# A change to a kernel

A Trainium2 kernel in raw Bass. Each change is traced through the code before it is run; then its result is given, and at the end why.

## The inputs

From the reference program:

~~~python
D_MODEL = 1024
BATCH = 1
SEQ = 256
DEPTH = 2
N_A = DEPTH // 2
PLE_DIM = 256
NORM_EPS = 1e-6
L2_EPS = 1e-6
GDN_QK_HEADS = 8
GDN_V_HEADS = 16
GDN_HEAD_DIM = 128
GDN_CONV = 4
GDN_CHUNK = 64
GDN_QK_W = GDN_QK_HEADS * GDN_HEAD_DIM
GDN_V_W = GDN_V_HEADS * GDN_HEAD_DIM
GDN_CONV_W = 2 * GDN_QK_W + GDN_V_W
GDN_IN_W = GDN_CONV_W + GDN_V_W + 2 * GDN_V_HEADS
NSA_HEADS = 16
NSA_GROUPS = 4
NSA_HEAD_DIM = 64
NSA_REP = NSA_HEADS // NSA_GROUPS
CMP_BLOCK = 32
CMP_STRIDE = 16
CMP_HIDDEN = 256
SEL_BLOCK = 64
SEL_TOPK = 16
WINDOW = 512
Q_BLOCK = 128
FORCED_SCORE = 1e4
NSA_Q_W = NSA_HEADS * NSA_HEAD_DIM
NSA_QG_W = NSA_Q_W + 3 * NSA_HEADS
NSA_KV_W = 6 * NSA_GROUPS * NSA_HEAD_DIM
FFN_HIDDEN = ((8 * D_MODEL + 3 * 256 - 1) // (3 * 256)) * 256
kernel_name = "yoco_gdn_nsa_hybrid"
_drawn_inputs = setup_inputs
def setup_inputs(seed: int = 0) -> dict:
    key = jax.random.key(seed)
    ks = jax.random.split(key, 24)
    f32 = jnp.float32
    n_b = DEPTH - N_A
    def nrm(k, shape, fan_in):
        return jax.random.normal(k, shape, f32) * (fan_in ** -0.5)
    def gain(k, shape):
        return 1.0 + 0.05 * jax.random.normal(k, shape, f32)
    dt = jnp.exp(jax.random.uniform(ks[10], (N_A, GDN_V_HEADS), f32, math.log(1e-3), math.log(1e-1)))
    return {
        "x": jax.random.normal(ks[0], (BATCH, SEQ, D_MODEL), f32),
        "p": jax.random.normal(ks[1], (DEPTH, BATCH, SEQ, PLE_DIM), f32),
        "mix_pre_norm": gain(ks[2], (DEPTH, D_MODEL)),
        "mix_post_norm": gain(ks[3], (DEPTH, D_MODEL)),
        "ffn_pre_norm": gain(ks[4], (DEPTH, D_MODEL)),
        "ffn_post_norm": gain(ks[5], (DEPTH, D_MODEL)),
        "gdn_w_in": nrm(ks[6], (N_A, D_MODEL, GDN_IN_W), D_MODEL),
        "gdn_conv_w": nrm(ks[7], (N_A, GDN_CONV, GDN_CONV_W), GDN_CONV),
        "gdn_a_log": jnp.log(jax.random.uniform(ks[8], (N_A, GDN_V_HEADS), f32, 1.0, 16.0)),
        "gdn_dt_bias": dt + jnp.log(-jnp.expm1(-dt)),
        "gdn_o_norm": gain(ks[9], (N_A, GDN_HEAD_DIM)),
        "gdn_w_out": nrm(ks[11], (N_A, GDN_V_W, D_MODEL), GDN_V_W),
        "kv_norm": gain(ks[12], (D_MODEL,)),
        "kv_w": nrm(ks[13], (D_MODEL, NSA_KV_W), D_MODEL),
        "cmp_pos": 0.1 * jax.random.normal(ks[14], (2, CMP_BLOCK, NSA_HEAD_DIM), f32),
        "cmp_w1": nrm(ks[15], (2, CMP_BLOCK * NSA_HEAD_DIM, CMP_HIDDEN), CMP_BLOCK * NSA_HEAD_DIM),
        "cmp_w2": nrm(ks[16], (2, CMP_HIDDEN, NSA_HEAD_DIM), CMP_HIDDEN),
        "nsa_w_qg": nrm(ks[17], (n_b, D_MODEL, NSA_QG_W), D_MODEL),
        "nsa_w_o": nrm(ks[18], (n_b, NSA_Q_W, D_MODEL), NSA_Q_W),
        "ffn_w_in": nrm(ks[19], (DEPTH, D_MODEL, 2 * FFN_HIDDEN), D_MODEL),
        "ffn_w_out": nrm(ks[20], (DEPTH, FFN_HIDDEN, D_MODEL), FFN_HIDDEN),
        "ple_w_in": nrm(ks[21], (DEPTH, PLE_DIM, D_MODEL), PLE_DIM),
        "ple_w_gate": nrm(ks[22], (DEPTH, D_MODEL, D_MODEL), D_MODEL),
    }
def setup_inputs(seed=0):
    import zlib
    import numpy as np
    out = dict(_drawn_inputs(seed))
    spreads = {}
    factors = {}
    for name, (base, spread) in spreads.items():
        noise = np.random.default_rng([zlib.crc32(name.encode()), seed]).standard_normal(out[name].shape)
        drawn = base * np.exp(spread * noise) if base else spread * noise
        out[name] = __import__('jax').numpy.asarray(drawn.astype(out[name].dtype))
    for name, factor in factors.items():
        out[name] = (out[name] * factor).astype(out[name].dtype)
    return out
~~~

## The kernel

This version passes the check below. Parts that the changes do not touch are left out, as marked.

~~~python
from contextlib import ExitStack
import concourse.bass as bass
from concourse import mybir
P = 128
T = 256
TT = T // P
DM = 1024
KD = DM // P
HK, HV, HD = 8, 16, 128
CONVW = (2 * HK + HV) * HD
FFN = 2816
KF = FFN // P
NH, NG, ND = 16, 4, 64
NR = NH // NG
# ... lines 15 to 54 left out
def build(nc, x, p, mix_pre_norm, mix_post_norm, ffn_pre_norm, ffn_post_norm, gdn_w_in, gdn_conv_w, gdn_a_log,
          gdn_dt_bias, gdn_o_norm, gdn_w_out, kv_norm, kv_w, cmp_pos, cmp_w1, cmp_w2, nsa_w_qg, nsa_w_o,
          ffn_w_in, ffn_w_out, ple_w_in, ple_w_gate, out):
    with ExitStack() as ctx:
        def sb(name, shape, dt=F32):
            return ctx.enter_context(nc.sbuf_tensor(name, shape, dt))
        def sem(name):
            return ctx.enter_context(nc.semaphore(name))
# ... lines 63 to 84 left out
        ident = sb("ident", [P, P])
# ... lines 86 to 105 left out
        gates = sb("gates", [P, TT, 3 * NH])
# ... lines 107 to 117 left out
        cst = sb("cmp_stats", [P, 3, TT * NH])
# ... lines 119 to 128 left out
                    n *= v
                v = base[:, used[0]:used[0] + n]
                used[0] += n
                assert used[0] <= base.shape[1], used[0]
                names = "abcde"[:len(shape)]
                return v.rearrange(f"p ({' '.join(names)}) -> p {' '.join(names)}", **dict(zip(names, shape))) \
                    if len(shape) > 1 else v
            return take
        ar = views(gdn[:, 8192:])
        rows = ar(P)
        crows = ar(P)
        wba = ar(KD, 2 * HV)
        wgt = ar(KD, 3 * NH)
        ar = views(gdn)
        dA = ar(2, 4, P)
        dQ = ar(2, 4, P)
        eq = ar(4, P)
        gtri = ar(2, 4, P)
        W = ar(2, 4, P)
        TTp = ar(2, 2, P)
        ktok = ar(2, 2, P)
        yb = ar(2, 2, P)
        bv = ar(2, 4, P)
        Ss = ar(4, P)
        vn = ar(2, 4, P)
        osb = ar(2, 4, P)
        zs = ar(TT, 4, P)
        ar = views(scrf)
        osq = ar(4, P)
        Ap = ar(2, 8, 64)
        Wp = ar(2, 2, P)
        acc = views(gdn[:, 10752:])(4, 2, T)
        xn = y
        qkvf = qkvT[:, :, :].rearrange("p a b -> p (a b)")
        pw1 = qkvf.rearrange("p (v c n) -> p v c n", v=2, c=16)
        ar = views(scrf[:, 2048:4096])
        sil = ar(2, TT, T)
        hdn = ar(2, TT, T)
        ar = views(gdn[:, 4096:])
        kdup = ar(2, NG, T)
        vtk = ar(TT, 2, T)
        ckv = ar(2, 2, T)
        ablk = ar(2, 16, 61)
        hid = ar(2, 2, 60)
        vrep = ar(NG, ND)
        cb = ar(2, 2)
# ... lines 175 to 180 stand in the diff
        vz = ar(NG, NR, ND)
        pr0 = ar(2, 2, 2, P)
        pr1 = ar(2, 2, 2, T)
        pts = ar(2, 2, 2, 3, P)
        ps = ctx.enter_context(nc.psum_tensor("ps", [P, 8, 512], F32))
        def bank(b, *shape):
            n = 1
            for v in shape:
                n *= v
            v = ps[:, b, 0:n]
            names = "abcd"[:len(shape)]
            return v.rearrange(f"p ({' '.join(names)}) -> p {' '.join(names)}", **dict(zip(names, shape))) \
                if len(shape) > 1 else v
        def over(ap, axis, n):
            shape = list(ap.shape)
            shape.insert(axis, n)
            return ap.unsqueeze(axis).to_broadcast(shape)
        def gain(col, k):
            return vecs[:, col + k:col + k + 1]
        MIXPRE, MIXPOST, FFNPRE, FFNPOST, KVN, ONORM, POS = (0, 8), (16, 24), (32, 40), (48, 56), 64, 72, 96
        landed = [sem("landed0"), sem("landed1")]
        ring = landed + [sem(f"ring{i}") for i in range(2, RING)]
        S = {}
        for name in ("wt_act wt_dve hi_done lo_done hi_first lo_first unit_done x_in x_in1 w_first vec0_in vec_in small_in gain_in "
                     "cst_pool cst_dve mixg_ps mixg_sb xn_act xn_dve xt_ps h_ready "
                     "h_sq sq_ready root_done rpost_done xhi_done xlo_done vec_ps vec_sb pre_root rcol_done rb_ps rpre_done "
                     "res_ps res_sb ss_b fin_ps tr_ps ht_ps g_ps ple_m kv_ps v_sb kv_sb q_sb tk_ps tk_sb ba_ps ba_dve ba_act "
                     "tap_done conv_dve conv_extra conv_done silu_done l2_sq sum_ps sum_sb sumt_ps l2_dve l2_root cum_ps cum_act cum_dve "
                     "gtri_done kq_ps dA_ps dA_ex dQ_ps dQ_ex eq_ps eq_ex a_sb qk_sb qdec_sb kt_ps ktok_sb vt_ps bv_sb w_init "
                     "y_ps y_sb t_ps t_sb ap_sb wp_sb zq_hi zq_lo hi_half wq_hi mk_dve p0_act mx0_dve z_ps w_upd u_ps vn_sb fv_sb s_ps s_sb ks_ps r1_sb o_ps o_sb o_sq on_dve on_root on_rec ot_sb "
                     "ot_ps ohi_done olo_done zs_sb "
                     "sg_done hid_done fhi_done flo_done pt_ps phi_done plo_done sgm_done "
                     "ablk_act ablk_dve pts_act w1_in hid_ps hb_sb hid_sb kc_ps kc_sb "
                     "gt_ps gt_dve gt_done cs_ps cs_dve cs_act pct_ps pct_sb fx_dve "
                     "sc_ps mx_dve p_act rl_dve pw_dve ptr_ps av_ps ahi alo out_st").split():
            S[name] = sem(name)
        def block_copies(copy, v, done, between=None):
            for par in range(2):
                if par and between:
                    between()
                for e in range(2):
                    src = ckv[64 * e:64 * e + 64, v].rearrange("p t (n c r) -> p c t n r", c=8, r=2)[:, :, :, :, par]
                    dst = ablk[64 * par:64 * par + 64, v, :, 0:60].rearrange("p c (t e n) -> p c t e n", t=2, e=2)
                    for half in range(2):
                        for t in range(2):
                            last = copy(dst[:, 8 * half:8 * half + 8, t, e, :], src[:, :, t, half:half + NC], *cargs(v))
                        last.then_inc(done, 1)
            copy(ablk[:, v, :, 60], vecs[:, POS + 16 * v:POS + 16 * v + 16], *cargs(v)).then_inc(done, 1)
        def cargs(v):
            return (ACT.Copy,) if v == 0 else ()
# ... lines 231 to 271 left out
        def _(sp):
            def halves(q, dst, src, n):
                for e in range(2):
                    part = slice(0, n // 2) if e == 0 else slice(n // 2, n)
# ... lines 276 to 309 left out
            for u in range(1, 2 * PAIRS["qkv"]):
# ... lines 311 to 313 left out
                for part in (slice(0, 4), slice(4, 8)):
# ... lines 315 to 344 left out
        def _(pool):
# ... lines 346 to 369 left out
            sel(ident[:, :], ident[:, :], ALU.not_equal, 1.0, 0, [[-1, P]], 1)
# ... lines 371 to 373 left out
            sel(identb[:, :], ident[:, :], ALU.is_ge, 0.0, 0, [[0, P]], 0)
# ... lines 375 to 388 left out
            for part in range(8):
                pool.wait_ge(S["unit_done"], U0["fin0"] + 2 * part + 2)
                pool.dma_start(pw1[:, part // 4, 4 * (part % 4):4 * (part % 4) + 4, :],
# ... lines 392 to 396 left out
        def _(pe):
            mm = nc.tensor.matmul
            def transpose(o, i):
                return nc.tensor.transpose(o, i, ident[:, :])
            def unit_products(q, b, xh, xl, tile, k, start, stop):
                o, col = bank(b, 2, T)[:, tile, :], k * UW + tile * P
                mm(o, whi[:, q, col:col + P], xh(k), start=start, stop=False, skip_group_check=True)
                mm(o, whi[:, q, col:col + P], xl(k), start=False, stop=False, skip_group_check=True)
                return mm(o, wlo[:, q, col:col + P], xh(k), start=False, stop=stop, skip_group_check=True)
# ... lines 406 to 411 left out
            def token_products(q, n, b, xs, a, kk, k0, first, end):
                hi, lo = xs(k0 + kk, a)
                o, w_h, w_l = bank(b, NW), whi[:, q, kk * NW:(kk + 1) * NW], wlo[:, q, kk * NW:(kk + 1) * NW]
                mm(o, hi, w_h, start=first and kk == 0, stop=False, skip_group_check=True)
                mm(o, hi, w_l, start=False, stop=False, skip_group_check=True)
                return mm(o, lo, w_h, start=False, stop=end and kk == n - 1, skip_group_check=True)
# ... lines 418 to 444 left out
            def token(a):
                return slice(a * P, (a + 1) * P)
# ... lines 447 to 473 left out
            def logit_rows(c0, n, b, hi_k, lo_k):
                o, cols = ps[0:n, b, 0:T], slice(c0, c0 + n)
                for k in range(KD):
                    mm(o, wtok[:, 0, k, cols], hi_k(k), start=k == 0, stop=False)
                    mm(o, wtok[:, 0, k, cols], lo_k(k), start=False, stop=False)
                    last = mm(o, wtok[:, 1, k, cols], hi_k(k), start=False, stop=k == KD - 1)
                last.then_inc(S["tk_ps"], 1)
            def logit_cols(n, b, count, done):
                pe.wait_ge(S["tk_sb"], count)
                for a in range(TT):
                    last = nc.tensor.transpose(bank(b, TT, n)[:, a, :], tkr[0:n, a * P:(a + 1) * P], ident[0:n, 0:n])
# ... lines 485 to 487 left out
            nc.tensor.transpose(bank(0, 16), rows[0:16, :], ident[0:16, 0:16]).then_inc(S["mixg_ps"], 1)
# ... lines 489 to 496 left out
            def rstd_rows(n, b):
                pe.wait_ge(S["rcol_done"], n)
                for a in range(TT):
                    last = mm(bank(b, TT, P)[:, a, :], rcol[:, a:a + 1].to_broadcast([P, P]), ident[:, :], start=True,
                              stop=True)
                last.then_inc(S["rb_ps"], 1)
            def head_sums(u):
                pe.wait_ge(S["l2_sq"], u + 1)
                for tile in range(2):
                    n = 2 * u + tile
                    last = mm(ps[0:16, 0, 0:T], selt[:, 15 - n:31 - n], scr[:, n, :], start=n == 0, stop=n == 15,
                              skip_group_check=True)
# ... lines 509 to 522 left out
            for u in range(1, 2 * PAIRS["qkv"]):
# ... lines 524 to 534 left out
                if u == 11:
                    pe.wait_ge(S["sum_sb"], 1)
                    for a in range(TT):
                        last = nc.tensor.transpose(bank(4, TT, 16)[:, a, :], tkr[0:16, token(a)], ident[0:16, 0:16])
# ... lines 539 to 542 left out
            mm(bank(6, 2, 32)[:, 0, :], tri_le[:, :], gflat, start=True, stop=True)
            mm(bank(6, 2, 32)[:, 1, :], tri_gt[:, :], gflat, start=True, stop=True).then_inc(S["cum_ps"], 1)
            def decay_rows(j, c):
# ... lines 546 to 549 left out
                mm(o, identb[:, :], over(causb[:, :], 1, 4), start=True, stop=False, skip_group_check=True)
                for n in range(4):
                    last = mm(o[:, n, :], gtri[:, c, n, :], tri_gt[:, :], start=False, stop=n == 3, skip_group_check=True)
                last.then_inc(S["dA_ps"], 1)
            def delta(j):
                def keys(c):
# ... lines 556 to 561 left out
                    for i in range(2):
                        k_, q_ = qkvT[:, HK + 2 * j + i, token(c)], qkvT[:, 2 * j + i, token(c)]
                        mm(bank(2 + c, 4, P)[:, i, :], k_, k_, start=True, stop=True)
                        last = mm(bank(2 + c, 4, P)[:, 2 + i, :], k_, q_, start=True, stop=True)
# ... lines 566 to 582 left out
                def y_products(v, c):
# ... lines 584 to 590 left out
                    for n in range(2):
                        pair = slice(2 * n, 2 * n + 2)
                        r = odd(W[:, c, pair, :], b) if v else odd(over(ident[:, :], 1, 2), b)
# ... lines 594 to 597 left out
                        last = mm(bank((4, 0)[c], 2, P)[:, n, :], a_, r, start=True, stop=True)
# ... lines 599 to 606 left out
                def z_products(v, c):
# ... lines 608 to 612 left out
                    for n in range(2):
                        last = mm(bank(2 + c, 2, P)[:, n, :], TTp[:, c, n, :] if v else even0[:, :], yb[:, c, n, :],
# ... lines 615 to 644 left out
                mm(bank(1, 4, P), ones[:, :], gtri[:, 1], start=True, stop=True).then_inc(S["eq_ps"], 1)
# ... lines 646 to 658 left out
                for n in range(4):
                    last = mm(bank(4, 4, P)[:, n, :], W[:, 0, n, :], bv[:, 0, n, :], start=True, stop=True)
# ... lines 661 to 664 left out
                for n in range(4):
                    last = mm(bank(2, 4, P)[:, n, :], ktok[:, 0, n // 2, :], bv[:, 0, n, :], start=True, stop=True)
# ... lines 667 to 670 left out
                for n in range(4):
                    last = mm(bank(4, 4, P)[:, n, :], qkvT[:, HK + 2 * j + n // 2, P:T], Ss[:, n, :], start=True, stop=True)
                last.then_inc(S["ks_ps"], 1)
                for n in range(4):
                    last = mm(bank(1, 4, P)[:, n, :], dQ[:, 0, n, :], vn[:, 0, n, :], start=True, stop=True)
# ... lines 676 to 680 left out
                for n in range(4):
                    last = mm(bank(2, 4, P)[:, n, :], W[:, 1, n, :], bv[:, 1, n, :], start=True, stop=True)
                last.then_inc(S["u_ps"], 1)
                pe.wait_ge(S["qdec_sb"], j + 1)
                for n in range(4):
                    mm(bank(3, 4, P)[:, n, :], eq[:, n, :], Ss[:, n, :], start=n == 0, stop=False, skip_group_check=True)
# ... lines 687 to 689 left out
                for n in range(4):
                    last = mm(bank(3, 4, P)[:, n, :], dQ[:, 1, n, :], vn[:, 1, n, :], start=False, stop=n == 3,
                              skip_group_check=True)
# ... lines 693 to 710 left out
            def ffn_and_ple(layer):
# ... lines 712 to 754 left out
                post_stage(fout_, FOUT_K, ((2, 3), (0, 1)), hidden_tok,
                           lambda k: pe.wait_ge(S["flo_done"], blocks + k // 2 + 1) if k % 2 == 0 else None, after_first)
                def gate_spot(k, a):
                    return bank((2, 0)[a] + k // 4, 4, P)[:, k % 4, :]
                pe.wait_ge(S["plo_done"], layer + 1)
                for u in range(2):
                    pe.wait_ge(S["lo_done"], U0[pin_] + u + 1)
                    for c in range(2):
                        for a in range(TT):
                            o, s, col = bank(4 + 2 * c + a, NW), place(pin_, u), u * DM + c * NW
                            mm(o, phl[:, u, token(a)], whi[:, s, col:col + NW], start=u == 0, stop=False, skip_group_check=True)
                            mm(o, phl[:, u, token(a)], wlo[:, s, col:col + NW], start=False, stop=False, skip_group_check=True)
                            last = mm(o, phl[:, 2 + u, token(a)], whi[:, s, col:col + NW], start=False, stop=u == 1,
                                      skip_group_check=True)
                    last.then_inc(S["unit_done"], 1)
                    turned_rows(u, hb + 4, gate_spot)
                g0 = x0 + 16
                for c in range(2):
                    for u in range(2):
                        pe.wait_ge(S["lo_done"], U0[gate_] + 2 * c + u + 1)
                        if u == 0:
                            pe.wait_ge(S["xlo_done"], g0 + (2, 4)[c])
                        unit_by_token(place(gate_, u), 4, ((2, 3), (0, 1))[c], x_tok, 4 * u, u == 0, u == 1, "g_ps" if u else None,
                                      (lambda k, a: pe.wait_ge(S["xlo_done"], g0 + 2 * a + u + 1)) if c == 0 else None)
                        if layer == 0 and (c, u) == (1, 0):
                            shared_turned(0)
            def shared_turned(c):
                pe.wait_ge(S["h_ready"], 8 + 2 * c + 2)
                for a in range(TT):
                    for k in range(4 * c, 4 * c + 4):
                        last = transpose(bank(4 + 2 * c + k % 2, 2, T)[:, k // 2 - 2 * c, token(a)], h[:, a, k * P:(k + 1) * P])
                last.then_inc(S["ht_ps"], 1)
            ffn_and_ple(0)
            pe.wait_ge(S["lo_done"], U0["kv"] + 1)
            unit_by_token(place("kv", 0), 4, (2, 3), big_tok8, 0, True, False, None,
                          lambda k, a: pe.wait_ge(S["xlo_done"], 28 + k + 1), lambda: shared_turned(1))
            pe.wait_ge(S["lo_done"], U0["kv"] + 2)
            unit_by_token(place("kv", 1), 4, (2, 3), big_tok8, 4, False, True, "kv_ps",
                          lambda k, a: pe.wait_ge(S["xlo_done"], 28 + k + 1))
            rstd_rows(3, 1)
            for u in range(2, 6):
                if u == 3:
                    pe.wait_ge(S["rpre_done"], 2)
                if u > 3:
                    pe.wait_ge(S["v_sb"], u - 3)
                stage_unit("kv", u % 2, bighi, biglo8, u // 2, u - 2)
            pe.wait_ge(S["w1_in"], 128)
# ... lines 802 to 814 stand in the diff
            logit_cols(3 * NH, 7, 2, S["gt_ps"])
            pe.wait_ge(S["hid_sb"], 4)
            for e in range(2):
                last = mm(bank(6, 60), w2k[:, e].rearrange("p d n -> p (d n)"), hid[:, 0, e, :], start=e == 0, stop=e == 1)
            last.then_inc(S["kc_ps"], 1)
            pe.wait_ge(S["gt_dve"], 2)
            for gr in range(NG):
                for e in range(2):
                    last = mm(ps[0:60, 7, gr * ND:(gr + 1) * ND],
                              hrep[:, gr, e, :], w2v[:, e, :], start=e == 0, stop=e == 1)
            last.then_inc(S["kc_ps"], 1)
            def cmp_scores(hf, b):
                for a in range(TT):
                    for m in range(4):
                        last = mm(bank(b, TT, 4, 2 * NC)[:, a, m, :], qT[:, 4 * hf + m, token(a)],
                                  kcz[:, 2 * hf + m // 2].rearrange("p e n -> p (e n)"), start=True, stop=True)
                last.then_inc(S["cs_ps"], 1)
            def cmp_turned(hf, b):
                pe.wait_ge(S["cs_dve"], 9 * hf + 9)
                for gg in range(2):
                    for a in range(TT):
                        last = transpose(bank(b, 2, T)[0:60, gg, token(a)],
                                         cs[:, hf, a, NR * gg:NR * gg + NR, :].rearrange("p h n -> p (h n)"))
                last.then_inc(S["pct_ps"], 1)
            halves = (slice(0, 64), slice(64, 128))
            def scores(p, t):
                g = p // 2
                if p:
                    pe.wait_ge(S["p_act" if t else "p0_act"], 2 * p)
                o = [bank(2 + 2 * e, 2, T) if t else bank(3 + 2 * e, 2, P) for e in range(2)]
                for b in range(2):
                    for e in range(2):
                        mm(o[e][:, b, :], qT[halves[e], p, token(t)], kdup[halves[e], b, g, 0:(t + 1) * P], start=b == 0,
                           stop=False, skip_group_check=True)
                for half in range(2):
                    for e in range(2):
                        last = mm(o[e][:, :, t * P:(t + 1) * P], maskh[halves[e], 0, half, :],
                                  over(maskh[halves[e], 1, half, :], 1, 2), start=False, stop=half == 1, skip_group_check=True)
                        if half:
                            last.then_inc(S["sc_ps"], 1)
            def turned(p, e):
                for b in range(2):
                    pe.wait_ge(S["pw_dve"], 4 * p + 2 * e + b + 1)
                    if p or e:
                        pe.wait_ge(S["pts_act"], 4 * p + 2 * e + b - 1)
                    if p == 0 and b == 0:
# ... lines 861 to 868 left out
            def output(p):
# ... lines 870 to 878 left out
                o = [ps[halves[e], par, 0:T] for e in range(2)]
                for b in range(2):
                    vb = [vtk[:, s, b, ND * g:ND * g + ND] for s in range(2)]
                    for e in range(2):
                        mm(o[e], vb[0], pts[:, par, e, b, 0:2, :].rearrange("p s q -> p (s q)"), start=b == 0, stop=False,
                           skip_group_check=True)
                    for e in range(2):
                        mm(o[e][:, P:T], vb[1], pts[:, par, e, b, 2, :], start=False, stop=False, skip_group_check=True)
                for e in range(2):
                    last = mm(o[e], vz[:, g, 2 * par + e, :], pct[:, g, :], start=False, stop=True, skip_group_check=True)
# ... lines 889 to 928 left out
        def _(act):
# ... lines 930 to 934 left out
            def split(stage, q, i=0):
# ... lines 936 to 948 left out
                A(whi[:, place(stage, q), c0:c0 + n], ring_raw(u) if stage == "qkv" else raw[:, q, 0:n],
                  ACT.Copy).then_inc(S["hi_done"], 1)
            def split_halves(stage, q):
                act.wait_ge(landed[q], 16 * U0[stage] + 16 + 16 * q - RING_OFF)
                act.wait_ge(S["unit_done"], U0[stage] + q - 1)
                for part, done in ((slice(0, 2 * NW), "hi_half"), (slice(2 * NW, 4 * NW), "hi_done")):
                    A(whi[:, place(stage, q), part], raw[:, q, part], ACT.Copy).then_inc(S[done], 1)
            act.wait_ge(S["cst_dve"], 1)
            act.dma_start(rows[0:16], mix_pre_norm.rearrange("a (k p) -> (a k) p", p=P)).then_inc(S["vec0_in"], 16)
            def pre_norm(n, ready):
# ... lines 959 to 963 left out
                A(rcol[:, :], ssq[:, 2, :], ACT.Sqrt, bias=epsc[:, 0:1], scale=1.0 / DM).then_inc(S["pre_root"], 1)
            def x_item(n, dst, src, scale=None):
                if n >= 2:
                    act.wait_ge(S["xlo_done"], n - 1)
                if scale is None:
                    A(dst, src, ACT.Copy).then_inc(S["xhi_done"], 1)
                else:
                    A(dst, src, ACT.Copy, scale=scale).then_inc(S["xhi_done"], 1)
            def root(n, a):
                act.wait_ge(S["ss_b"], n + 1)
                act.wait_ge(S["sq_ready"], 4 * n + 2 + a + 1)
                A(rpost[:, a:a + 1], ssq[:, 1, a:a + 1], ACT.Sqrt, bias=wbias[:, a:a + 1],
# ... lines 976 to 1008 left out
            A(rcol[:, :], ssq[:, 2, :], ACT.Sqrt, bias=epsc[:, 0:1], scale=1.0 / DM).then_inc(S["pre_root"], 1)
            act.wait_ge(S["rcol_done"], 1)
            A(xn[:, 0, :], h[:, 0, :], ACT.Copy, scale=rcol[:, 0:1]).then_inc(S["xn_act"], 1)
            act.wait_ge(S["mixg_sb"], 1)
            for k in range(KD):
                act.wait_ge(S["xt_ps"], k + 1)
                A(xhi[:, k, :], bank((k + 1) % 8, T), ACT.Copy, scale=mixg[:, k:k + 1]).then_inc(S["xhi_done"], 1)
                if k == 1:
                    act.wait_ge(S["w_first"], 16)
                    A(whi[:, 0, 0:4 * UW], raw[:, 0, 0:4 * UW], ACT.Copy).then_inc(S["hi_first"], 1)
                if k == 3:
                    act.wait_ge(landed[0], 16)
                    A(whi[:, 0, 4 * UW:], raw[:, 0, 4 * UW:], ACT.Copy).then_inc(S["hi_done"], 1)
            split("qkv", 1)
            table(ACT.Silu)
            def taps(u):
# ... lines 1025 to 1029 left out
                for n in range(2):
                    A(acc[:, u % 4, n, :], bank(QKV_BANKS[u % 4], 2, T)[:, n, :], ACT.Copy,
                      scale=cw[:, 3, 2 * u + n:2 * u + n + 1]).then_inc(S["tap_done"], 1)
            def silu_qkv(u):
                act.wait_ge(S["conv_done"], u + 1)
                A(qkvT[:, 2 * u:2 * u + 2, :], acc[:, u % 4], ACT.Silu).then_inc(S["silu_done"], 1)
# ... lines 1036 to 1038 left out
            for u in range(14):
# ... lines 1040 to 1043 left out
                if u == 3:
                    act.wait_ge(S["small_in"], 16 * 9)
                    A(wtok[:, 0, :, 0:2 * HV], wba, ACT.Copy).then_inc(S["wt_act"], 1)
                    A(wtok[:, 0, :, 2 * HV:], wgt, ACT.Copy).then_inc(S["wt_act"], 1)
                if u == 11:
# ... lines 1049 to 1052 left out
                    table(ACT.Silu)
# ... lines 1054 to 1056 left out
            def quarter(u, part):
# ... lines 1058 to 1061 left out
                c4 = slice(part * 512, (part + 1) * 512)
                A(whi[:, q, c4], raw[:, q, c4], ACT.Copy).then_inc(S["hi_done" if part == 3 else "zq_hi"], 1)
# ... lines 1064 to 1073 left out
            def delta(j):
                def turned(v, c):
                    act.wait_ge(S["t_ps"], 12 * j + 2 * (v - 1) + c + 1)
                    A(TTp[:, c], bank((5, 1)[c], 2, P), ACT.Copy).then_inc(S["t_sb"], 1)
                def w_packed(v, c):
                    act.wait_ge(S["w_upd"], 14 * j + 2 * (v - 1) + c + 1)
                    act.wait_ge(S["w_init"], 2 * j + c + 1)
                    A(Wp[:, c].rearrange("p n (h i) -> p (n h) i", i=64).rearrange("p h (m b) -> p h m b", b=1 << v),
                      even(W[:, c], 1 << v), ACT.Copy).then_inc(S["wp_sb"], 1)
                def a_packed(v):
# ... lines 1084 to 1087 left out
                    A(Ap[:, v % 2].rearrange("p h (m b) -> p h m b", b=1 << v),
                      even(dA.rearrange("p c h i -> p (c h) i"), 1 << v), ACT.Copy).then_inc(S["ap_sb"], 1)
                if j:
                    act.wait_ge(S["u_ps"], 2 * j)
                for c in range(2):
                    A(even(W[:, c], 1), even(over(ident[:, :], 1, 4), 1), ACT.Copy).then_inc(S["w_init"], 1)
# ... lines 1094 to 1096 left out
                for c in range(2):
                    act.wait_ge(S["dQ_ps"], 2 * j + c + 1)
                    A(dQ[:, c], bank((5, 1)[c], 4, P), ACT.Copy).then_inc(S["dQ_ex"], 1)
# ... lines 1100 to 1102 left out
                A(ktok, bank(5, 2, 2, P), ACT.Copy).then_inc(S["ktok_sb"], 1)
# ... lines 1104 to 1123 left out
                A(Ss, bank(2, 4, P), ACT.Copy).then_inc(S["s_sb"], 1)
                if j < 3:
                    silu_qkv(13 + j)
                else:
                    table(ACT.Silu)
                act.wait_ge(S["unit_done"], U0["z"] + 2 * j + 2)
                for a in range(TT):
                    A(zs[:, a], bank(6 + a, 4, P), ACT.Silu).then_inc(S["zs_sb"], 1)
# ... lines 1132 to 1149 left out
            def o_out(c, j):
# ... lines 1151 to 1153 left out
                A(osb[:, c], bank((1, 3)[c], 4, P), ACT.Copy).then_inc(S["o_sb"], 1)
# ... lines 1155 to 1161 left out
            def o_split_hi_part(j, banks):
                for half in range(2):
                    act.wait_ge(S["ot_ps"], 2 * j + half + 1)
                    A(osplit[:, 2 * HK + 4 * j + 2 * half:2 * HK + 4 * j + 2 * half + 2, :], bank(banks[half], 2, T), ACT.Copy,
# ... lines 1166 to 1173 left out
            def ffn_and_ple(layer):
# ... lines 1175 to 1181 left out
                def silu_part(i, par, a):
# ... lines 1183 to 1186 left out
                    A(sil[:, par, a, :], bank(2 * par + a, 2, T)[:, 0, :], ACT.Silu,
                      scale=rcol[:, a:a + 1]).then_inc(S["sg_done"], 1)
                def hidden_hi(i, par):
                    act.wait_ge(S["tr_ps"], i + (blocks + 1))
                    A(big[:, bass.ds(i * 2, 2), :], bank(4 + par, 2, T), ACT.Copy).then_inc(S["fhi_done"], 1)
# ... lines 1192 to 1205 left out
                table(ACT.Silu)
# ... lines 1207 to 1211 left out
                def extra(u):
                    if u == 2:
                        hidden_hi(10, 0)
                    if u == 3:
                        act.wait_ge(S["pt_ps"], layer + 1)
                        A(phl[:, 0:2, :], bank(6, 2, T), ACT.Copy).then_inc(S["phi_done"], 1)
# ... lines 1218 to 1223 left out
                        x_item(x0 + 16 + 2 * a + hh, xhi[:, 4 * hh:4 * hh + 4, a * P:(a + 1) * P],
                               bank((2, 0)[a] + hh, 4, P))
                split(gate_, 1)
                def ends(c, a):
                    return (slice(0, 256), slice(256, NW)) if (layer, c, a) == (1, 1, 1) else (slice(0, NW),)
                def sigmoid(c, a):
                    if a == 0:
                        act.wait_ge(S["g_ps"], 2 * layer + c + 1)
                    else:
                        act.wait_ge(S["unit_done"], U0[gate_] + 2 * c + 2)
                    if c:
                        act.wait_ge(S["h_ready"], hb + 8 + a + 1)
                    for part in ends(c, a):
                        A(sgm[:, a, part], bank(((2, 3), (0, 1))[c][a], NW)[:, part], ACT.Sigmoid).then_inc(S["sgm_done"], 1)
                split(gate_, 0, 1)
                sigmoid(0, 0)
                split(gate_, 1, 1)
                sigmoid(0, 1)
                if layer == 0:
                    split("kv", 0)
                    shared_part(0)
                sigmoid(1, 0)
                sigmoid(1, 1)
            def shared_part(c):
                act.wait_ge(S["ht_ps"], 5 + c)
                for k in range(4 * c, 4 * c + 4):
                    x_item(28 + k, big[:, k, :], bank(4 + 2 * c + k % 2, 2, T)[:, k // 2 - 2 * c, :], gain(KVN, k))
            post(0, "gout", ((0, 6), (2, 7)), "fin0", o_split_hi)
            ffn_and_ple(0)
            split("kv", 1)
            shared_part(1)
            split("kv", 0, 1)
            pre_norm(3, lambda a: 8 + 2 + a + 1)
            act.wait_ge(S["rcol_done"], 3)
            act.wait_ge(S["kv_ps"], 1)
            A(vtk[:, 0], bank(2, 2, T), ACT.Copy, scale=rcol[:, 0:1]).then_inc(S["v_sb"], 1)
            split("kv", 1, 1)
            A(vtk[:, 1], bank(3, 2, T), ACT.Copy, scale=rcol[:, 1:2]).then_inc(S["v_sb"], 1)
            act.wait_ge(S["rb_ps"], 1)
            A(rpre[:, :], bank(1, T), ACT.Copy).then_inc(S["rpre_done"], 1)
            A(rq, bank(1, T), ACT.Copy, scale=ND ** -0.5).then_inc(S["rpre_done"], 1)
            for k in range(KD):
                x_item(36 + k, xhi[:, k, :], bank(4 + 2 * (k // 4) + k % 2, 2, T)[:, (k // 2) % 2, :], gain(MIXPRE[1], k))
            split("kv", 0, 2)
            act.wait_ge(S["kv_sb"], 1)
            block_copies(A, 0, S["ablk_act"], lambda: split("kv", 1, 2))
# ... lines 1270 to 1276 stand in the diff
            split("q", 0, 1)
            split("q", 1, 1)
            act.wait_ge(S["gt_dve"], 2)
            A(gates[:, :, :], gates[:, :, :], ACT.Sigmoid).then_inc(S["gt_done"], 1)
            table(ACT.Exp)
            def cmp_exp(hf):
                act.wait_ge(S["cs_dve"], 9 * hf + 4)
                A(cs[:, hf], cs[:, hf], ACT.Exp).then_inc(S["cs_act"], 1)
            def cmp_copy(hf, b):
                act.wait_ge(S["pct_ps"], hf + 1)
                A(pct[0:60, 2 * hf:2 * hf + 2, :], ps[0:60, b, 0:512].rearrange("p (a b) -> p a b", a=2),
                  ACT.Copy).then_inc(S["pct_sb"], 1)
            def exps(p):
                for e in range(2):
                    i, s1, s0 = 2 * (p % 2) + e, bank(2 + 2 * e, 2, T), bank(3 + 2 * e, 2, P)
                    act.wait_ge(S["mx0_dve"], 2 * p + e + 1)
                    if p >= 2:
                        act.wait_ge(S["ptr_ps"], 4 * p + 2 * e - 6)
                    for b in range(2):
                        last = A(pr0[:, p % 2, e, b, :], s0[:, b, :], ACT.Exp, bias=hst[:, i, 1, b:b + 1],
                                 accum_out=hst[:, i, 2, b:b + 1])
                    last.then_inc(S["p0_act"], 1)
                    act.wait_ge(S["mx_dve"], 2 * p + e + 1)
                    for b in range(2):
                        last = A(pr1[:, p % 2, e, b, :], s1[:, b, :], ACT.Exp, bias=hst[:, i, 1, 2 + b:3 + b],
                                 accum_out=hst[:, i, 2, 2 + b:3 + b])
                    last.then_inc(S["p_act"], 1)
            def turned(p, e):
                if p >= 2:
                    act.wait_ge(S["av_ps"], p - 1)
                for b in range(2):
                    act.wait_ge(S["ptr_ps"], 4 * p + 2 * e + b + 1)
                    A(pts[:, p % 2, e, b], bank(6 + b, 3, P), ACT.Copy).then_inc(S["pts_act"], 1)
            def out_hi(p):
                act.wait_ge(S["av_ps"], p + 1)
                A(big[:, p, :], bank(p % 2, T), ACT.Copy).then_inc(S["ahi"], 1)
            def wo_quarter(m):
                u, part = divmod(m, 4)
                if part == 0:
                    act.wait_ge(landed[u], 16 * U0["wo"] + 16 + 16 * u - RING_OFF)
                    act.wait_ge(S["unit_done"], U0["wo"] + u - 1)
                c4 = slice(part * 512, (part + 1) * 512)
                A(whi[:, place("wo", u), c4], raw[:, u, c4], ACT.Copy).then_inc(S["hi_done" if part == 3 else "wq_hi"], 1)
            exps(0)
            cmp_exp(0)
            turned(0, 0)
            turned(0, 1)
            exps(1)
            cmp_copy(0, 0)
# ... lines 1326 to 1344 left out
        def _(dve):
# ... lines 1346 to 1354 left out
            def split_half(stage, q, part):
# ... lines 1356 to 1359 left out
                cols = slice(2 * NW * part, 2 * NW * (part + 1))
# ... lines 1361 to 1364 left out
            for t, v in ((rows, 0.0), (ident[:, :], 0.0), (epsc[:, 0:1], EPS), (epsc[:, 1:2], 1.0), (ones[:, :], 1.0),
# ... lines 1366 to 1412 left out
            def logit_copy(n, b, count):
                dve.wait_ge(S["tk_ps"], count)
                V.tensor_copy(tkr[0:n, :], ps[0:n, b, 0:T]).then_inc(S["tk_sb"], 1)
# ... lines 1416 to 1473 left out
            for u in range(15):
                if u == 10:
                    dve.wait_ge(S["sum_ps"], 1)
                    V.tensor_copy(tkr[0:16, :], ps[0:16, 0, 0:T]).then_inc(S["sum_sb"], 1)
# ... lines 1478 to 1486 left out
                if u == 4:
                    for n, (cols, w) in enumerate(((slice(0, 2 * HV), wba), (slice(2 * HV, 80), wgt))):
                        dve.wait_ge(S["wt_act"], n + 1)
                        V.tensor_tensor(wtok[:, 1, :, cols], w, wtok[:, 0, :, cols], ALU.subtract).then_inc(S["wt_dve"], 1)
                if u == 6:
                    logit_copy(2 * HV, 6, 1)
# ... lines 1493 to 1498 left out
            def quarter(u, part):
# ... lines 1500 to 1504 left out
                c4 = slice(part * 512, (part + 1) * 512)
# ... lines 1506 to 1513 left out
            def delta(j):
# ... lines 1515 to 1525 left out
                def y_out(v, c):
                    dve.wait_ge(S["y_ps"], 14 * j + 2 * v + c + 1)
                    m = masks[:, v, :] if v else ident[:, :]
                    V.tensor_tensor(yb[:, c], bank((4, 0)[c], 2, P), over(m, 1, 2), ALU.mult).then_inc(S["y_sb"], 1)
                def update(v, c):
# ... lines 1531 to 1536 left out
                    V.tensor_tensor(w, w if v else odd(over(ident[:, :], 1, 4), 1), z, ALU.subtract).then_inc(S["w_upd"], 1)
# ... lines 1538 to 1634 left out
            def post(n, name, banks, following, ready, extra=None, x_part=None):
# ... lines 1636 to 1652 left out
                for a in range(TT):
# ... lines 1654 to 1660 left out
                    for hh in range(2):
                        part = slice(hh * NW, (hh + 1) * NW)
# ... lines 1663 to 1666 left out
            def ffn_x_part(layer, a, ks):
                for k in ks:
                    tok = slice(a * P, (a + 1) * P)
                    x_item((8, 44)[layer] + (k // 4) * 8 + a * 4 + k % 4, xlo[:, k, tok],
                           bank(4 + 2 * a + k % 2, 4, P)[:, k // 2, :], xhi[:, k, tok], gain(FFNPRE[layer], k))
            def ffn_and_ple(layer):
# ... lines 1673 to 1717 left out
                def ends(c, a):
                    return (slice(0, 256), slice(256, NW)) if (layer, c, a) == (1, 1, 1) else (slice(0, NW),)
# ... lines 1720 to 1723 left out
                        dve.wait_ge(S["sgm_done"], m)
                        V.tensor_tensor(sgm[:, a, part], sgm[:, a, part], bank(4 + 2 * c + a, NW)[:, part],
                                        ALU.mult).then_inc(S["ple_m"], 1)
                        dve.wait_ge(S["ple_m"], m)
                        hh = h[:, a, c * NW + part.start:c * NW + part.stop]
                        V.tensor_tensor(hh, hh, sgm[:, a, part], ALU.add).then_inc(S["h_ready"], 1)
                split(gate_, 0, 1)
                ple(0, 0)
                split(gate_, 1, 1)
                ple(0, 1)
                if layer == 0:
                    split("kv", 0)
                    shared_part(0)
                ple(1, 0)
                ple(1, 1)
            def shared_part(c):
                for k in range(4 * c, 4 * c + 4):
                    x_item(28 + k, big[:, KD + k, :], bank(4 + 2 * c + k % 2, 2, T)[:, k // 2 - 2 * c, :], big[:, k, :],
                           gain(KVN, k))
            post(0, "gout", ((0, 6), (2, 7)), "fin0", 0, o_split_lo, lambda a, ks: ffn_x_part(0, a, ks))
            ffn_and_ple(0)
            split("kv", 1)
            shared_part(1)
            split("kv", 0, 1)
            rstd(3)
            split("kv", 1, 1)
            for k in range(KD):
                x_item(36 + k, xlo[:, k, :], bank(4 + 2 * (k // 4) + k % 2, 2, T)[:, (k // 2) % 2, :], xhi[:, k, :],
                       gain(MIXPRE[1], k))
            def times_row(dst, b, stage, u, row, done):
                dve.wait_ge(S["unit_done"], U0[stage] + u + 1)
                return V.tensor_tensor(dst, bank(b, 2, T), over(row, 1, 2), ALU.mult).then_inc(S[done], 1)
            dve.wait_ge(S["rpre_done"], 2)
            times_row(ckv[:, 0], 0, "kv", 2, rpre[:, :], "kv_sb")
            split("kv", 0, 2)
            times_row(ckv[:, 1], 1, "kv", 3, rpre[:, :], "kv_sb")
            split("kv", 1, 2)
            dve.wait_ge(S["kv_sb"], 2)
            block_copies(V.tensor_copy, 1, S["ablk_dve"])
            for b in range(2):
                dve.wait_ge(S["unit_done"], U0["kv"] + 5 + b)
                for e in range(2):
                    src = slice(64 * e, 64 * e + 64)
                    for d in range(2):
                        dst = kdup[64 * d:64 * d + 64, b].rearrange("p (t h) s -> p t h s", h=2)[:, :, e, :]
                        last = V.tensor_tensor(dst, bank(2 + b, 2, T)[src], over(rpre[src, :], 1, 2), ALU.mult)
# ... lines 1770 to 1778 stand in the diff
                              over(hid[:, 1, e, :].rearrange("p (g n) -> p g n", g=NG), 2, NR))
            V.memset(pct, 0.0)
            V.memset(vz, 0.0)
            for n, m in enumerate((identb, causb)):
                for e in range(2):
                    for half in range(2):
                        last = V.tensor_copy(maskh[64 * e:64 * e + 64, n, half, :], m[64 * half:64 * half + 64, :])
            last.then_inc(S["mk_dve"], 1)
            def q_out(u):
                times_row(qT[:, 2 * u:2 * u + 2, :], u % 2, "q", u, rq, "q_sb")
            def maxima(p, e, t):
                dve.wait_ge(S["sc_ps"], 4 * p + 2 * t + e + 1)
                i, o = 2 * (p % 2) + e, bank(2 + 2 * e, 2, T) if t else bank(3 + 2 * e, 2, P)
                V.tensor_reduce(out=hst[:, i, 1, 2 * t:2 * t + 2], in_=o, axis=AX, op=ALU.max,
                                negate=True).then_inc(S["mx_dve" if t else "mx0_dve"], 1)
            n_cs = [0]
            def csw(ins):
                ins.then_inc(S["cs_dve"], 1)
                n_cs[0] += 1
                dve.wait_ge(S["cs_dve"], n_cs[0])
            def cmp_shifted(hf, b):
                dve.wait_ge(S["cs_ps"], hf + 1)
                csf, m = cs[:, hf].rearrange("p a h n -> p (a h) n"), cst[:, 0, 16 * hf:16 * hf + 16]
                csw(V.tensor_tensor(cs[:, hf], bank(b, TT, NH // 2, NC), over(cmask[:, :, :], 2, NH // 2), ALU.add))
                csw(V.tensor_reduce(out=m, in_=csf, axis=AX, op=ALU.max))
                csw(V.tensor_scalar(m, m, -1e25, None, ALU.max))
                csw(V.tensor_tensor(csf, csf, over(m, 2, NC), ALU.subtract))
            def cmp_weighted(hf):
                dve.wait_ge(S["cs_act"], hf + 1)
                csf = cs[:, hf].rearrange("p a h n -> p (a h) n")
                l, w = cst[:, 1, 16 * hf:16 * hf + 16], cst[:, 2, 16 * hf:16 * hf + 16]
                csw(V.tensor_reduce(out=l, in_=csf, axis=AX, op=ALU.add))
                csw(V.tensor_scalar(l, l, 1e-30, None, ALU.max))
                csw(V.reciprocal(l, l))
                dve.wait_ge(S["gt_done"], 1)
                g4 = gates[:, :, :].rearrange("p a (h b) -> p a h b", b=3)
                csw(V.tensor_tensor(w.rearrange("p (a h) -> p a h", a=TT), l.rearrange("p (a h) -> p a h", a=TT),
                                    g4[:, :, 8 * hf:8 * hf + 8, 0], ALU.mult))
                csw(V.tensor_tensor(csf, csf, over(w, 2, NC), ALU.mult))
            n_rl = [0]
            def weights(p, e):
                i, par, head = 2 * (p % 2) + e, p % 2, 2 * p + e
                dve.wait_ge(S["p_act"], 2 * p + e + 1)
                l = hst[:, i, 2, :]
                l2 = l.rearrange("p (a b) -> p a b", a=TT)
                V.reciprocal(l, l).then_inc(S["rl_dve"], 1)
# ... lines 1825 to 1839 left out
            for a in range(TT):
                V.tensor_scalar(gates[:, a, :], bank(7, TT, 3 * NH)[:, a, :], rcol[:, a:a + 1], None,
# ... lines 1842 to 1845 left out
            for e in range(2):
                half = slice(64 * e, 64 * e + 64)
                V.tensor_copy(kcz[half, :, e, :], ps[half, 6, 0:60].rearrange("p (g n) -> p g n", g=NG)).then_inc(S["kc_sb"], 1)
            V.tensor_copy(vrep[0:60], ps[0:60, 7, 0:256].rearrange("p (g d) -> p g d", g=NG)).then_inc(S["kc_sb"], 1)
            def wo_quarter(m):
# ... lines 1851 to 1855 left out
                c4 = slice(part * 512, (part + 1) * 512)
# ... lines 1857 to 1915 left out
~~~

## The check

Each version is built for the chip and then run in the instruction-level simulator with its race detector on. The run must end, and the outputs must be finite and agree with the reference within bounds. A version can fail by a data race, a semaphore race, a deadlock, NaN or inf, wrong values, a read of memory that it has not written, or a refusal by the build. The simulator fills memory that was never written with NaN and refuses most reads of bytes that still belong to an earlier tile. The race detector takes semaphore waits and drains, with what follows from them, as order. Queue order serves between TensorE's matmuls and transposes, except in the row-tile case below; on another engine it does not order a compute instruction's write after an earlier compute instruction's read, whatever the distance. It also counts as data races, when nothing orders them, two engines on one PSUM bank and 32-partition quadrant, reads included; two matmuls from different row tiles of one tiling mode into one bank and quadrant; and two Pool instructions in which different Q7 cores both read or both write the same 16 partitions, the cores being counted from each operand's start partition. A wait on an engine's compute instruction covers its earlier compute instructions. Most reads of SBUF or PSUM bytes last written under another tensor's name are refused, padding included.

## Change 1, to the kernel above

~~~diff
--- before.py
+++ after.py
@@ -175,6 +175,7 @@
         hrep = ar(NG, 2, 60)
         cs = ar(2, TT, NH // 2, NC)
         rq = ar(T)
+        hpre = ar(256)
         qT = scr[:, 0:8, :]
         ar = views(qkvf)
         pct = ar(NG, T)
@@ -802,13 +803,19 @@
             pe.wait_ge(S["ablk_act"], 9)
             pe.wait_ge(S["ablk_dve"], 9)
             pe.wait_ge(S["xlo_done"], 44)
-            for v in range(2):
-                for e in range(2):
-                    for c in range(16):
-                        last = mm(bank(4 + v, 2, 61)[:, e, :], pw1[:, v, c, e * P:(e + 1) * P], ablk[:, v, c, :],
-                                  start=c == 0, stop=c == 15)
+            for c in range(16):
+                for v in range(2):
+                    last = mm(ps[64 * v:64 * v + 61, 4, 0:256], ablk[:, v, c, :], pw1[:, v, c, :], start=c == 0, stop=c == 15,
+                              skip_group_check=True)
             last.then_inc(S["hid_ps"], 1)
             logit_rows(2 * HV, 3 * NH, 7, x_hi, x_lo)
+            pe.wait_ge(S["hb_sb"], 2)
+            for v in range(2):
+                rows_ = slice(64 * v, 64 * v + 61)
+                for e in range(2):
+                    last = nc.tensor.transpose(bank(4 + v, 2, 61)[:, e, :], hpre[rows_, e * P:(e + 1) * P],
+                                               ident[rows_, rows_])
+            last.then_inc(S["hid_ps"], 1)
             for q in range(2):
                 pe.wait_ge(S["kv_sb"], q + 1)
                 stage_unit("q", q, x_hi, x_lo, 0, q)
@@ -1270,7 +1277,9 @@
             split("q", 0)
             split("q", 1)
             table(ACT.Silu)
-            act.wait_ge(S["hb_sb"], 2)
+            act.wait_ge(S["hid_ps"], 1)
+            A(hpre[0:61, :], ps[0:61, 4, 0:256], ACT.Copy).then_inc(S["hb_sb"], 1)
+            act.wait_ge(S["hb_sb"], 4)
             for v in range(2):
                 for e in range(2):
                     A(hid[:, v, e, :], bank(4 + v, 2, 61)[:, e, 0:60], ACT.Silu, bias=cb[:, v, e:e + 1]).then_inc(S["hid_sb"], 1)
@@ -1770,9 +1779,11 @@
                 last.then_inc(S["kv_sb"], 1)
                 split("q", b)
             dve.wait_ge(S["hid_ps"], 1)
+            V.tensor_copy(hpre[64:125, :], ps[64:125, 4, 0:256]).then_inc(S["hb_sb"], 1)
+            logit_copy(3 * NH, 7, 2)
+            dve.wait_ge(S["hid_ps"], 2)
             for v in range(2):
                 V.tensor_copy(cb[:, v], bank(4 + v, 2, 61)[:, :, 60]).then_inc(S["hb_sb"], 1)
-            logit_copy(3 * NH, 7, 2)
             dve.wait_ge(S["hid_sb"], 4)
             for e in range(2):
                 V.tensor_copy(hrep[:, :, e, :].rearrange("p g (r n) -> p g r n", r=NR),
~~~

### Trace

1. Hunks in order.
 - Views: `hpre = ar(256)` is added after `rq`, in the `gdn[:, 4096:]` arena.
 - PE: the hidden product swaps its operands. `ablk[:, v, c, :]` is now stationary and `pw1[:, v, c, :]` moving, into `ps[64 * v:64 * v + 61, 4, 0:256]`. After `logit_rows`, a wait `hb_sb >= 2`, four transposes of `hpre` into `bank(4 + v, 2, 61)`, and a second `hid_ps`.
 - ACT: waits `hid_ps >= 1`, copies rows 0:61 of bank 4 to `hpre`, then waits `hb_sb >= 4` in place of 2.
 - DVE: copies rows 64:125, does `logit_copy` earlier, waits `hid_ps >= 2`, then makes the two `cb` copies.

2. Space. Arena words: kdup 2048, vtk 1024 (3072), ckv 1024 (4096), ablk 1952 (6048), hid 240 (6288), vrep 256 (6544), cb 4 (6548), hrep 480 (7028). NC is 15, since four groups fill 60 columns, so cs is 480 (7508); rq 256 (7764); hpre 256 (8020). `acc = views(gdn[:, 10752:])(4, 2, T)` takes 2048 words and passes the bounds assert, so `gdn` has at least 12800 columns and this arena at least 8704. The assert holds, and no SBUF is added.

3. Who else owns gdn columns 11860 to 12115? `acc` spans 10752 to 12799. Its last readers are the `silu_qkv` calls, up to u = 15. The first arena ends at 10240 and the rows/wba/wgt one at 9088. A write to `hpre` follows `hid_ps >= 1`, and PE gets there only after layer 0's `delta` steps, FFN and the kv stage, all of which follow the Silu results by semaphores. `acc` is therefore dead and its accesses ordered. Allocations in the omitted lines are not visible. The tensor name stays `gdn`.

4. Product shape. K = 128, M = 61, N = 256. The result is `ablk.T @ pw1`, 61 × 256 for each v, which is the transpose of the earlier two 128 × 61 blocks side by side. Column 60 of `ablk` (the position vector) becomes row 60. Both operands were already matmul operands together, so their dtypes pair. 256 fp32 are 1 KiB, inside one bank.

5. Do the two interleaved groups clear each other's bits? v = 0 writes partitions 0-60, quadrants 0 and 1; v = 1 writes 64-124, quadrants 2 and 3. Trips: c = 0 starts both, c = 7 adds to both, c = 15 stops both. The Trainium skill's PSUM page gives a zero region of bank × written quadrants and calls groups in different quadrants independent. Output at start partition 64 with K = 128 is also what `output` does with `ps[halves[e], par, 0:T]`. Both matmuls use all rows, so no two row tiles meet in bank 4. Only the v = 1, c = 15 matmul increments, and a wait on it covers the earlier ones.

6. Is bank 4 free at the first product? `pe.wait_ge(S["xlo_done"], 44)` remains. It covers `x_item` 36 to 43, whose banks are 4, 5, 6 and 7, and each DVE item there reads the `xhi` that ACT wrote, so ACT's reads of these banks are done too.

7. Do the evacuations collide? ACT reads bank 4 on partitions 0-60 and DVE on 64-124. They may overlap in time, in disjoint quadrants, which the check permits. PE meanwhile writes bank 7 in `logit_rows`. DVE's `logit_copy` reads bank 7 only after `tk_ps >= 2`.

8. Can `hb_sb >= 2` be met by the wrong increments? There are four in all: ACT's copy, DVE's copy, two `cb` copies. The last two stand behind `hid_ps >= 2`, which PE signals only after its wait for 2. The value 2 thus means exactly both `hpre` copies. That orders PE's read of `hpre`, and its overwrite of bank 4 after both readers. ACT's wait for 4 needs every increment.

9. Transposes. v = 0: in `hpre[0:61, 128 cols]`, identity `ident[0:61, 0:61]`, out `[128, 61]` in bank 4. v = 1: rows 64:125 with `ident[64:125, 64:125]`, the diagonal block, out in bank 5. Operands start at partition 64 with 61 rows, inside one 64-row tile. Rows 61-63 of `hpre` are never written and never read. Two row tiles, 0 and 64, write, but into banks 4 and 5. They are fp32, so the pairing rule for narrow transposes does not apply. e = 0 and e = 1 take separate columns and neither accumulates.

10. Later users of banks 4 and 5: `scores` puts row tile 64 (e = 1) there, where v = 0 used row tile 0 in bank 4. PE first passes `pe.wait_ge(S["hid_sb"], 4)`, and the ACT instructions behind it waited for `hb_sb >= 4`, thus for the transposes. The printed `kc_ps` code stands before it; the call sites of `scores` are left out.

11. Deadlock? ACT's `split("q", 0)` and `split("q", 1)` now stand before something PE needs. Their visible slot condition has the form `U0[stage] + q - 1`, so at most all kv units, which PE finished before the hidden product. DVE's `split("q", b)` comes before its `hid_ps` wait and needs only ACT's halves. DVE then needs `tk_ps >= 2`, which PE gives before its new wait. PE goes on at `hb_sb = 2`, DVE at `hid_ps = 2`, ACT at 4, DVE at `hid_sb = 4`. No cycle appears. The body of `split` is partly left out.

12. Moved and overlaid bytes. `V.memset(pct, 0.0)` and the `vz` memset overlay `pw1`, but follow `hid_sb >= 4`, thus all products. `logit_copy` moves above the `cb` copies, with its own `tk_ps` wait, and `logit_cols` still waits for `tk_sb` 2. `cb` is written before the Silu by `hb_sb >= 4`. Then DVE reads nothing in banks 4 or 5 until `hid_sb`, so ACT's Silu reads of them are alone.

13. Values. After the transposes, `bank(4 + v, 2, 61)[:, e, n]` holds hidden unit e·128 + partition for block n, as before, with column 60 as the bias. An fp32 copy and an fp32 transpose add no visible rounding, and ACT's Copy is in every table set.

14. Weighing. No fault was found. The riskiest new access is PE's overwrite of bank 4 while two engines read it out, closed by `pe.wait_ge(S["hb_sb"], 2)`. What remains is an unseen owner of the `hpre` columns, or a builder check on the transpose at partition 64. The forecast is a pass.

Verdict before the run: it passes the check (chance of passing: 87 in 100).

### Result

The version passed the check. It also gave the right result on a Trainium2 chip.

## Why change 1 passed

A near version failed with a data race:

~~~text
PsumBankConflict: PSUM bank conflict (core 0): PE WRITE(ps) and the earlier PE WRITE(ps) both use PSUM bank 5, partitions 0-31, and nothing orders them: the earlier instruction is PE instruction #3145 and engine PE is only synchronized with PE instructions through #3119. PSUM collision: two Tensor Engine matmuls from different row tiles (stationary operands at SBUF partitions 0 and 64, tiling mode 64x128) write the same PSUM bank quadrant (partitions 0-127 and 0-127) without ordering. The PE array runs different row tiles of one tiling mode concurrently; on trn2 this is NRT error 1004 (PSUM_COLLISION) at 4 or more fp32 columns per matmul and silently wrong sums at 1-2 columns.
[cut]
~~~

From that version to this one:

~~~diff
--- before.py
+++ after.py
@@ -814,5 +814,5 @@
                 rows_ = slice(64 * v, 64 * v + 61)
                 for e in range(2):
-                    last = nc.tensor.transpose(bank(5, 2, 2, 61)[:, v, e, :], hpre[rows_, e * P:(e + 1) * P],
+                    last = nc.tensor.transpose(bank(4 + v, 2, 61)[:, e, :], hpre[rows_, e * P:(e + 1) * P],
                                                ident[rows_, rows_])
             last.then_inc(S["hid_ps"], 1)
@@ -1283,5 +1283,5 @@
             for v in range(2):
                 for e in range(2):
-                    A(hid[:, v, e, :], bank(5, 2, 2, 61)[:, v, e, 0:60], ACT.Silu, bias=cb[:, v, e:e + 1]).then_inc(S["hid_sb"], 1)
+                    A(hid[:, v, e, :], bank(4 + v, 2, 61)[:, e, 0:60], ACT.Silu, bias=cb[:, v, e:e + 1]).then_inc(S["hid_sb"], 1)
             split("q", 0, 1)
             split("q", 1, 1)
@@ -1784,5 +1784,5 @@
             dve.wait_ge(S["hid_ps"], 2)
             for v in range(2):
-                V.tensor_copy(cb[:, v], bank(5, 2, 2, 61)[:, v, :, 60]).then_inc(S["hb_sb"], 1)
+                V.tensor_copy(cb[:, v], bank(4 + v, 2, 61)[:, :, 60]).then_inc(S["hb_sb"], 1)
             dve.wait_ge(S["hid_sb"], 4)
             for e in range(2):
~~~

The easiest break is between the four transposes of `hpre`. For v = 0 they read partitions 0-60 and for v = 1 partitions 64-124, so they use row tiles 0 and 64 of one mode, and no wait stands between them. The Trainium skill's PSUM page says that different row tiles may not write one bank at the same time; the check counts two such writes of one tiling mode into one bank and quadrant as a race when no wait or drain orders them, queue order or not.

`bank(4 + v, 2, 61)[:, e, :]` keeps the tiles apart: v = 0 writes bank 4, v = 1 writes bank 5. The near version wrote `bank(5, 2, 2, 61)[:, v, e, :]`, so both tiles wrote bank 5 in disjoint columns, on all 128 partitions. Its message names this: rows from SBUF partitions 0 and 64, mode 64x128, bank 5. The earlier #3145 is likely a v = 0 transpose and the later write a v = 1 one. PE was synchronized only through #3119, likely the last hidden product, which `hb_sb >= 2` covers. `logit_rows` adds 24 matmuls after it, which fits.

The other new sharing also holds. The products write bank 4 in quadrants 0-1 and 2-3, the two copies read those halves separately, and `pe.wait_ge(S["hb_sb"], 2)` puts both copies before PE writes bank 4 again.

The trace in hindsight. The forecast was right. Step 9 decided it: "Two row tiles, 0 and 64, write, but into banks 4 and 5". The near version's run confirms that this separation is what counts. Steps 5, 7 and 8 close the shared bank 4.

Step 3 is false in "The first arena ends at 10240": the views from `dA` to `zs` add up to 10752, exactly where `acc` begins. `hpre` at 11860 to 12115 lies beyond both figures, so the conclusion stands.

Step 3 on other owners of those columns, step 10 on the call sites of `scores` and step 11 on the body of `split` rested on left-out lines. The pass settles, for the check, the doubts of step 14 about an unseen owner and a builder rule at partition 64; the right result on the chip agrees.

To carry over. When a change adds matmuls or transposes of one tiling mode whose operands start at SBUF partitions 0 and 64 with at most 64 rows and no wait or drain between them, check that the two row tiles do not write one PSUM bank and quadrant. Disjoint columns of one bank do not separate them.
